# A change to a kernel

A Trainium2 kernel in raw Bass. Each change is traced through the code before it is run; then its result is given, and at the end why.

## The inputs

From the reference program:

~~~python
D_MODEL = 1024
BATCH = 1
SEQ = 256
DEPTH = 4
CHUNK = 64
N_MIXERS = 3
A_HEADS = 16
A_HEAD_DIM = D_MODEL // A_HEADS
A_LEFT_CHUNKS = 8
A_BAND = (A_LEFT_CHUNKS + 1) * CHUNK
A_REL_CLIP = 128
B_HEADS = 4
B_KEY_DIM = D_MODEL // 2
B_VAL_DIM = D_MODEL
B_HK = B_KEY_DIM // B_HEADS
B_HV = B_VAL_DIM // B_HEADS
B_GATE_RANK = 16
B_GATE_TAU = 16.0
C_HEADS = 8
C_HEAD_DIM = D_MODEL // (2 * C_HEADS)
C_Q_BLOCK = 128
T5_BUCKETS = 32
T5_MAX_DIST = 128
FFN_HIDDEN = ((8 * D_MODEL + 3 * 256 - 1) // (3 * 256)) * 256
DN_ALPHA = (2.0 * DEPTH) ** 0.25
DN_BETA = (8.0 * DEPTH) ** -0.25
N_A = (DEPTH + 2) // 3
N_B = (DEPTH + 1) // 3
N_C = DEPTH // 3
LN_EPS = 1e-5
RMS_EPS = 1e-6
DEPTH_2 = 1
N_MEM = 256
A_HEADS_2 = 8
A_HEAD_DIM_2 = 64
A_WIDTH = A_HEADS_2 * A_HEAD_DIM_2
IDX_HEADS = 8
IDX_DIM = 64
TOPK_MAX = 256
Q_BLOCK = 128
CONV_WIDTH = 512
CONV_K = 3
X_HEADS = 4
X_HEAD_DIM = D_MODEL // X_HEADS
D_FF = 2816
ROPE_THETA = 10000.0
EPS = 1e-6
_drawn_inputs = setup_inputs
def setup_inputs(seed=0):
    out = dict(first_inputs(seed))
    for name, value in second_inputs(seed + 1).items():
        if name != "x":
            out[name + "_2"] = value
    return out
def setup_inputs(seed=0):
    import zlib
    import numpy as np
    out = dict(_drawn_inputs(seed))
    spreads = {}
    factors = {'a_rel_bias': 4.552,
     'b_b_g': 3.72,
     'b_g_norm': 6.476,
     'c_lam_q2': 3.849,
     'c_lam_k2': 2.903,
     'c_g_norm': 7.308,
     'ffn2_pre_g_2': 2.928,
     'ffn2_post_g_2': 4.27}
    for name, (base, spread) in spreads.items():
        noise = np.random.default_rng([zlib.crc32(name.encode()), seed]).standard_normal(out[name].shape)
        drawn = base * np.exp(spread * noise) if base else spread * noise
        out[name] = __import__('jax').numpy.asarray(drawn.astype(out[name].dtype))
    for name, factor in factors.items():
        out[name] = (out[name] * factor).astype(out[name].dtype)
    return out
~~~

## The kernel

This version passes the check below. Parts that the changes do not touch are left out, as marked.

~~~python
import math
from contextlib import ExitStack
import numpy as np
import concourse.bass as bass
from concourse import mybir
F32 = mybir.dt.float32
F32R = mybir.dt.float32r
ALU = mybir.AluOpType
ACT = mybir.ActivationFunctionType
AX = mybir.AxisListType
P = 128
D = 1024
S = 256
NB = S // P
KD = D // P
CH = 64
# ... lines 17 to 29 left out
A_H = 16
C_H = 8
# ... lines 32 to 38 left out
HEADS = (0, 2, 1, 3)
# ... lines 40 to 43 left out
    def next(self, *events):
        self.count += self.step
        for event in events:
            if self.counting:
                assert event not in self.value, event
                self.value[event] = self.count
            assert self.value[event] == self.count, event
        return self.sem, self.step
    def at(self, event):
        return self.sem, (self.value.get(event, 1) if self.counting else self.value[event])
# ... lines 54 to 66 left out
def build_program(nc, ins, out):
    with ExitStack() as ctx:
# ... lines 69 to 75 left out
        psum_full = signal("psum_full")
        turned = signal("turned")
        w_hi_full = signal("w_hi_full")
        x_hi_full = signal("x_hi_full")
        act_step = signal("act_step")
        w_lo_full = signal("w_lo_full")
        x_lo_full = signal("x_lo_full")
        dve_step = signal("dve_step")
        pool_step = signal("pool_step")
# ... lines 85 to 103 left out
        xT = [sbuf("xT_hi", [P, KD, S], F32R), sbuf("xT_lo", [P, KD, S], F32R)]
        ident = sbuf("ident", [P, P])
# ... lines 106 to 111 left out
        bank = [ctx.enter_context(nc.psum_tensor(f"bank{i}", [P, 1024], F32)) for i in range(4)]
        def half(i):
            return bank[i // 2][:, 512 * (i % 2):512 * (i % 2) + 512]
        units, first = [], {}
        def unit(w, row0, rows, c0, cols):
            src = w[row0:row0 + rows, c0:c0 + cols].rearrange("(t p) c -> p t c", p=P)
            units.append((src, rows // P, cols))
        def units_cols(w, c0, n, rows=D):
            for c in range(n):
                unit(w, 0, rows, c0 + c * 256, 256)
        def units_rows(w, rows, c0=0):
# ... lines 123 to 134 left out
        for st in STAGES:
# ... lines 136 to 146 left out
            elif st == "c":
                units_qkv(ins["c_w_qkv"][0])
                units_rows(ins["c_w_o"][0], D)
            elif st[0] == "f":
                w = ins["ffn_w_gate_up"][int(st[1])]
                units_ffn(w, 0, w, FF, ins["ffn_w_down"][int(st[1])])
            elif st[0] == "g":
                n = f"ffn{st[1]}"
                units_ffn(ins[f"{n}_w1_2"][0], 0, ins[f"{n}_w3_2"][0], 0, ins[f"{n}_w2_2"][0])
            elif st == "d":
                w = ins["w_in_2"][0]
                units_rows(w, D, 0)
                unit(w, 0, D, 1024, 200)
# ... lines 160 to 167 stand in the diff
                units_cols(w, 0, 4)
                units_rows(w, D, D)
                units_cols(ins["xattn_w_q_2"][0], 0, 4)
                units_rows(ins["xattn_w_o_2"][0], D)
        def parts(n):
            _, tiles, cols = units[n]
            return [x[n % SPLIT_SLOTS][:, 0:tiles * cols].rearrange("p (t c) -> p t c", c=cols) for x in (w_hi, w_lo)]
        def unit_halves(n):
            _, tiles, cols = units[n]
            return slice(0, tiles // 2 * cols), slice(tiles // 2 * cols, tiles * cols)
# ... lines 178 to 202 left out
        class Gla:
            def __init__(self, scope):
                arr = lambda name, shape: sbuf(f"b_{name}", shape, scope=scope)
                self.qT, self.kT = arr("qT", [P, 4, S]), arr("kT", [P, 4, S])
                self.v, self.rs = arr("v", [P, NB, D]), arr("silu_r", [P, NB, D])
                self.z, self.la, self.t1 = arr("gate", [P, 4, S]), arr("log_a", [P, 4, S]), arr("tmp", [P, 4, S])
                self.keep = arr("keep", [P, S])
                self.dec = arr("decay", [P, 4, S // CH])
                self.kd = arr("k_dec", [P, NB, 4, P])
                self.state = arr("state", [P, 2, 4, 256])
                self.g1, self.g2, self.bg = arr("g1", [P, KD, 16]), arr("g2", [16, 512]), arr("bg", [P, 4])
                self.low = arr("low", [16, S])
                self.gn = arr("gn", [P, 256])
        class Dsa:
            def __init__(self, scope):
                arr = lambda name, shape, dt=F32: sbuf(f"d_{name}", shape, dt, scope)
# ... lines 219 to 225 stand in the diff
                self.aT = [arr(f"oT_{k}", [P, 4, S], F32R) for k in ("hi", "lo")]
                self.top8 = arr("top8", [P, 8])
                self.cw = arr("conv_w", [P, 4, 3])
                self.sig = arr("sig_ga", [P, KD, S])
                self.relu = self.soft.p[:, 1]
                flat = self.rope[:, :, :].rearrange("p b n -> p (b n)")
                self.gate_b = flat[:, 0:4 * S].rearrange("p (t n) -> p t n", n=S)
                self.gate_c = flat[:, 4 * S:4 * S + 4 * (S + 2)].rearrange("p (t n) -> p t n", n=S + 2)
                self.sigb = work[:, :, :].rearrange("p b d -> p (b d)").rearrange("p (t n) -> p t n", n=S)
        class Cross:
            def __init__(self, scope):
                arr = lambda name, shape, dt=F32: sbuf(f"x_{name}", shape, dt, scope)
                self.mT = [arr("memT_hi", [P, KD, S], F32R), arr("memT_lo", [P, KD, S], F32R)]
# ... lines 239 to 241 left out
        at = {}
        mem_scope = ExitStack()
        for st in STAGES:
# ... lines 245 to 270 left out
        acc = [[half(2 * b + c) for c in range(2)] for b in range(NB)]
        closing = {}
        for st in STAGES:
# ... lines 274 to 283 left out
        before = dict(zip(STAGES, ("in", *STAGES[:-1])))
# ... lines 285 to 300 left out
        def with_fills(jobs, start, fills):
            left = list(start)
# ... lines 303 to 314 left out
        order_d = with_fills(4, [("F", i) for i in range(14, 28)], lambda n, left: {-2: 1, -1: 4}.get(n, 2))
        jobs_gb = [(g, b) for g in range(4) for b in range(NB)]
        jobs_bg = [(b, g) for b in range(NB) for g in range(2)]
        def tensor_program(e):
# ... lines 319 to 321 left out
                for k in banks:
                    for s, event in emptied[k]:
                        e.wait_ge(*s.at(event))
                    emptied[k] = []
            def take(u, t):
                part = u, 2 * t // units[u][1]
# ... lines 328 to 345 stand in the diff
                    width = min(512, cols - 512 * c)
                    if width <= 0:
                        continue
                    for t in range(tiles):
                        if later and t == 4:
                            later()
                        take(u, t)
                        for i, (ai, wi) in enumerate(PASSES):
                            mm = e.matmul(psums[c][:, 0:width], x[ai][:, k0 + t, b * P:(b + 1) * P], w[wi][:, t, 512 * c:512 * c + width],
                                          start=opens and t == 0 and i == 0, stop=closes and t == tiles - 1 and i == 2)
                if events:
                    mm.then_inc(*psum_full.next(*events))
            def turn(src, key, banks, tiles, ready):
                for q in range(0, tiles, 4):
                    n = min(4, tiles - q)
                    bk = banks[(q // 4) % len(banks)]
# ... lines 362 to 364 left out
                    for j in range(n):
                        tr = e.transpose(half(bk)[:, j * P:(j + 1) * P], src[:, (q + j) * P:(q + j + 1) * P], ident[:, :])
                    tr.then_inc(*turned.next((key, q // 4)))
# ... lines 368 to 378 left out
            def x_ready(st, b, q):
                e.wait_ge(*x_lo_full.at(((before[st], b), q)))
            def ext_products(*keys):
                for key in keys:
                    bk = ext_bank[key]
                    e.wait_ge(*tables_full[key].at(key))
                    clear(bk)
                    if key == "c":
                        mm = e.matmul(half(bk)[0:C_H, :], tab_c, sel_c, start=True, stop=True)
                    else:
                        for k, n in enumerate((P, P, 1)):
                            mm = e.matmul(half(bk)[0:A_H, :], tab_a[int(key[1])][0:n, k, :], sel_a[0:n, k, :], start=k == 0, stop=k == 2)
                    mm.then_inc(*psum_full.next(("ext", key)))
                    emptied[bk] = [(dve_step, ("ext", key))]
            def opening(st, x, ready, second, evacuated):
                u0 = first[st] if st != "x" else first[st] + 4
                clear(0, 1)
                for s in range(4):
                    if s % 2 == 0:
                        ready(0, s // 2)
                    if s == 3:
                        second()
                    rows(u0 + s, x, 0, 2 * s, acc[0], s == 0, s == 3, [(st, "open", 0)] if s == 3 else [])
                clear(2, 3)
                for s in range(4):
                    if s % 2 == 0:
                        ready(1, s // 2)
                    rows(u0 + s, x, 1, 2 * s, acc[1], s == 0, s == 3, [("unit", u0 + s)] + [(st, "open", 1)] * (s == 3))
                for b in range(NB):
                    for c in range(2):
                        emptied[2 * b + c] = [(evacuated(c), (st, "v", b, c))]
            def close(st, x, ready, done=(), between=()):
                u0, total, base = closing[st]
                psums = [[half(base + 2 * b + c) for c in range(2)] for b in range(NB)]
                tail = tail_of(st)
                between = list(between)
                if not done:
                    clear(*range(base, base + 4))
                for s in range(total):
                    if s not in tail and (s, 1) not in done:
                        for b in range(NB):
                            ready(s, b)
                            rows(u0 + s, x, b, 2 * s, psums[b], s == 0, False, [("unit", u0 + s)] if b else [])
                left = [[s for s in tail if (s, b) not in done] for b in range(NB)]
                for c in range(2):
                    for s in left[0]:
                        ready(s, 0)
                        rows(u0 + s, x, 0, 2 * s, psums[0], s == 0, s == total - 1, [(st, "acc", 0, c)] if s == left[0][-1] else [], [c])
                for c in range(2):
                    for s in left[1]:
                        if between:
                            between.pop(0)()
                        if c == 1 and s == left[1][-1]:
                            if st != STAGES[-1]:
                                hand_on(st, 0)
                        ready(s, 1)
                        rows(u0 + s, x, 1, 2 * s, psums[1], s == 0, s == total - 1,
                             [("unit", u0 + s)] * c + [(st, "acc", 1, c)] * (s == left[1][-1]), [c])
                for b in range(NB):
                    for c in range(2):
                        emptied[base + 2 * b + c] = [(dve_step, (st, "freed", b, c))]
            def ffn(st):
                f, u0 = at[st], first[st]
                for b in range(NB):
                    x_ready(st, b, 0)
                    clear(2 * b, 2 * b + 1)
                    for k in range(4):
                        ps = half(2 * b + k % 2)[:, 256 * (k // 2):256 * (k // 2) + 256]
                        names = [("unit", u0 + k)] if b else []
                        if k >= 2:
                            names.append((st, "gu"[k - 2], b))
                        rows(u0 + k, xT, b, 0, [ps], True, True, names, later=(lambda: x_ready(st, b, 1)) if k == 0 else None)
# ... lines 451 to 464 left out
                def ready(s, b):
                    if s < 2:
                        e.wait_ge(*x_lo_full.at(((st, "late", 1), 0)))
                    else:
                        e.wait_ge(*x_lo_full.at((st, "h", s)))
                close(st, f.hT, ready)
            def turn_p(st, n, slots, blocks):
                soft = at[st].soft
                e.wait_ge(*dve_step.at((st, "p", n)))
                for kb in range(blocks):
                    clear(6 + kb)
                    for i in range(slots):
                        tr = e.transpose(half(6 + kb)[:, i * P:(i + 1) * P], soft.p[:, n % 2, i, kb * P:(kb + 1) * P], ident[:, :])
                    tr.then_inc(*turned.next((st, "p", n, kb)))
                    emptied[6 + kb] = [(act_step, (st, "pT", n, kb))]
            def heads_to_rows(st, n, b, values_of):
                ps = half(6)[:, 0:2 * P].rearrange("p (t n) -> p t n", n=P)
                for sl in range(4):
                    pos = slice(64 * (HEADS[sl] % 2), 64 * (HEADS[sl] % 2) + 64)
                    for kb in range(b + 1):
                        mm = e.matmul(ps[pos, HEADS[sl] // 2, :], values_of(kb, HEADS[sl]), at[st].soft.pT[:, n % 2, kb, sl, :],
                                      start=kb == 0, stop=kb == b)
                mm.then_inc(*psum_full.next((st, "values", n)))
                emptied[6] = [(x_lo_full, (st, "o", n))]
            def mixer_ac(st):
# ... lines 490 to 498 left out
                def out_ready(s, b):
                    e.wait_ge(*x_lo_full.at(((st, "o", 2 * s + b), 0) if st == "c" else (st, "o", 2 * s + b)))
                for what, n in order_qk:
# ... lines 502 to 505 left out
                    elif what == "score":
# ... lines 507 to 510 left out
                        for sl in range(4):
# ... lines 512 to 515 left out
                            mm = e.matmul(half(4 + sl // 2)[:, 256 * (sl % 2):256 * (sl % 2) + nk],
# ... lines 517 to 521 left out
                    elif what == "values":
# ... lines 523 to 530 left out
                        if st == "c":
                            for q in range(2):
                                for kb in range(b + 1):
                                    mm = e.matmul(half(6)[:, q * P:(q + 1) * P], a.soft.pT[:, n % 2, kb, q, :],
# ... lines 535 to 548 left out
            def mixer_b():
# ... lines 550 to 558 left out
                for k in range(KD):
                    mm = e.matmul(half(4)[0:16, 0:S], m.g1[:, k, :], xf[:, k, :], start=k == 0, stop=k == KD - 1)
# ... lines 561 to 567 left out
                for h in range(4):
                    mm = e.matmul(bank[3][:, 256 * h:256 * h + 256], m.g2[:, h * P:(h + 1) * P], m.low[:, :], start=True, stop=True)
# ... lines 570 to 583 left out
                for b in range(NB):
                    clear(4 + b)
                    for h in range(4):
                        tr = e.transpose(half(4 + b)[:, h * P:(h + 1) * P], m.kT[:, h, b * P:(b + 1) * P], ident[:, :])
                    tr.then_inc(*turned.next((st, "kd", b)))
                    emptied[4 + b] = [(act_step, (st, "kd", b))]
                def chunk_kv(n):
# ... lines 591 to 596 left out
                    for h in range(4):
                        mm = e.matmul(bank[2 + n % 2][:, 256 * h:256 * h + 256], m.kd[at_rows, b, h, :], m.v[at_rows, b, 256 * h:256 * h + 256],
                                      start=True, stop=True)
                    mm.then_inc(*psum_full.next((st, "kv", n)))
                    emptied[b0] = emptied[b0 + 1] = [(dve_step, (st, "state", n))]
                def readout(n):
# ... lines 603 to 608 left out
                    for h in range(4):
                        mm = e.matmul(bank[b][at_rows, 256 * h:256 * h + 256], m.qT[:, h, n * CH:(n + 1) * CH], m.state[:, n % 2, h, :],
                                      start=True, stop=True)
                    mm.then_inc(*psum_full.next((st, "read", n)))
# ... lines 613 to 625 left out
                def ready(s, b):
                    e.wait_ge(*x_lo_full.at(((st, "o", b), 1)))
                close(st, xT, ready)
            def mixer_d():
                st, m, u0 = "d", at["d"], first["d"]
                opening(st, xT, lambda b, q: x_ready(st, b, q), lambda: hand_on(before[st], 1), lambda c: act_step)
                for b in range(NB):
                    clear(4 + b)
                    rows(u0 + 4, xT, b, 0, [half(4 + b)], True, True, [(st, "rest", b)] + ([("unit", u0 + 4)] if b else []))
                    emptied[4 + b] = [(act_step, (st, "rest", b))]
                def step(i):
                    c = i // 2
                    half_F(u0 + 5 + c, i % 2, xT, 0, c % 4)
                    if i % 2:
                        emptied[c % 4] = [(dve_step if c in (10, 11) else act_step, (st, "F", c))]
                def to_features(b):
                    e.wait_ge(*dve_step.at((st, "rope", b)))
                    for k, c0 in enumerate((0, 640)):
                        clear(4 + k)
                        for t in range(4):
# ... lines 646 to 655 stand in the diff
                to_features(0)
                step(4)
                step(5)
                to_features(1)
                e.wait_ge(*act_step.at((st, "k", 1, 1)))
                i = 6
                for b in range(NB):
                    nk = P * (b + 1)
                    for g in range(2):
                        clear(4, 5)
                        for sl in range(4):
                            h = 4 * g + HEADS[sl]
                            pos = slice(64 * (h % 2), 64 * (h % 2) + 64)
                            mm = e.matmul(half(4 + sl // 2)[:, 256 * (sl % 2):256 * (sl % 2) + nk], m.qiT[pos, h // 2, b * P:(b + 1) * P], m.kiT[pos, 0:nk],
                                          start=True, stop=True)
                        mm.then_inc(*psum_full.next((st, "index", b, g)))
# ... lines 672 to 676 left out
                for what, n in order_d:
# ... lines 678 to 682 left out
                    if what == "score":
                        clear(4, 5)
                        for sl in range(4):
                            h = 4 * g + HEADS[sl]
                            pos = slice(64 * (h % 2), 64 * (h % 2) + 64)
                            mm = e.matmul(half(4 + sl // 2)[:, 256 * (sl % 2):256 * (sl % 2) + nk], m.qaT[pos, h // 2, b * P:(b + 1) * P], m.kaT[pos, 0:nk],
                                          start=True, stop=True)
                        mm.then_inc(*psum_full.next((st, "score", n)))
                        emptied[4] = emptied[5] = [(dve_step, (st, "minus max", n, 3))]
                    elif what == "turn":
                        turn_p(st, n, 4, b + 1)
                    elif what == "values":
                        clear(6)
                        e.wait_ge(*act_step.at((st, "pT", n, b)))
                        heads_to_rows(st, n, b, lambda kb, h: m.proj[:, kb, 576:640])
# ... lines 698 to 715 stand in the diff
                uo = closing[st][0]
                e.wait_ge(*x_lo_full.at((("mem", 1, 4), 0)))
                for c in range(4):
                    for i in range(2):
                        half_F(u0 + c, i, m.mT, 0, c)
                    emptied[c] = [(act_step, (st, "k", c))]
                hand_on("d", 1)
# ... lines 723 to 725 left out
                for what, n in order_x:
                    if what == "F":
                        half_F(u0 + 8 + n // 2, n % 2, xT, 0, (n // 2) % 4)
# ... lines 729 to 731 left out
                    if what == "out":
                        s, b = n
                        e.wait_ge(*x_lo_full.at((st, "o", 2 * (s // 2) + b)))
# ... lines 735 to 739 left out
                    if what == "score":
                        e.wait_ge(*act_step.at((st, "q", 2 * g + 1)))
                        clear(4)
                        for q in range(2):
                            for k in range(2):
                                mm = e.matmul(half(4)[:, 256 * q:256 * q + 256], m.qT[:, 4 * g + 2 * q + k, b * P:(b + 1) * P], m.kT[:, 4 * g + 2 * q + k, :],
                                              start=k == 0, stop=k == 1)
                        mm.then_inc(*psum_full.next((st, "score", n)))
# ... lines 748 to 750 left out
                    elif what == "values":
# ... lines 752 to 755 left out
                        for q in range(2):
                            for d in range(2):
                                for kb in range(2):
                                    c0 = 256 * (2 * g + q) + d * P
                                    mm = e.matmul(half(5)[:, (2 * q + d) * P:(2 * q + d + 1) * P], m.v[:, kb, c0:c0 + P], m.soft.pT[:, n % 2, kb, q, :],
                                                  start=kb == 0, stop=kb == 1)
                        mm.then_inc(*psum_full.next((st, "values", n)))
                        emptied[5] = [(x_lo_full, (st, "o", n))]
                def ready(s, b):
                    e.wait_ge(*x_lo_full.at((st, "o", 2 * (s // 2) + b)))
# ... lines 766 to 779 left out
        def scalar_program(e):
            split = [0]
            def hi_to(n):
                while split[0] <= min(n, len(units) - 1):
                    u = split[0]
                    if u >= SPLIT_SLOTS:
                        e.wait_ge(*psum_full.at(("unit", u - SPLIT_SLOTS)))
                    e.wait_ge(*raw_full[u % RAW_SLOTS].at(u))
                    for k, sl in enumerate(unit_halves(u)):
                        e.activation(w_hi[u % SPLIT_SLOTS][:, sl], raw[u % RAW_SLOTS][:, sl], ACT.Copy).then_inc(*w_hi_full.next((u, k)))
                    split[0] += 1
            def turned_hi(dst, block, key, tiles, t0, banks, gain=None):
                for q in range(0, tiles, 4):
                    n = min(4, tiles - q)
                    ps = half(banks[(q // 4) % len(banks)])[:, 0:n * P].rearrange("p (t n) -> p t n", n=P)
                    hi = dst[0][:, t0 + q:t0 + q + n, block * P:(block + 1) * P]
# ... lines 796 to 822 left out
            def close(st, between=()):
                u0, total, _ = closing[st]
                tail = tail_of(st)
                for s in range(total):
                    if s not in tail and st not in began:
                        hi_to(u0 + s + 4)
                gather(st, 0, 0)
                gather(st, 0, 1)
                finish(st, 0)
                for step in between:
                    step()
                gather(st, 1, 0)
                if st != STAGES[-1]:
                    hand_on(st, 0)
                last = u0 + total + 3
                hi_to(last - len(tail) + 1)
                gather(st, 1, 1)
                hi_to(last - len(tail) + 2)
                finish(st, 1)
                hi_to(last)
# ... lines 843 to 942 left out
            def mixer_b():
# ... lines 944 to 975 left out
                def q_out(c):
                    e.wait_ge(*psum_full.at(("unit", u0 + 10 + c)))
                    e.activation(m.qT[:, 2 * c:2 * c + 2, :], half(c).rearrange("p (m n) -> p m n", n=S), ACT.Copy, scale=P ** -0.5).then_inc(*act_step.next((st, "q", c)))
                    hi_to(u0 + 14 + c)
                q_out(0)
                for b in range(NB):
                    e.wait_ge(*turned.at((st, "kd", b)))
                    e.activation(m.kd[:, b, :, :], half(4 + b).rearrange("p (h n) -> p h n", n=P), ACT.Copy).then_inc(*act_step.next((st, "kd", b)))
# ... lines 984 to 994 left out
            def mixer_d():
                st, m, u0 = "d", at["d"], first["d"]
                hand_on(before[st], 1)
                def evacuate(b):
                    e.wait_ge(*psum_full.at((st, "open", b)))
                    for c in range(2):
                        e.activation(m.proj[:, b, 512 * c:512 * c + 512], acc[b][c], ACT.Copy).then_inc(*act_step.next((st, "v", b, c)))
                opening_units(st, evacuate)
                hi_to(u0 + 8)
                for b in range(NB):
                    e.wait_ge(*psum_full.at((st, "rest", b)))
                    e.activation(m.proj[:, b, 1024:1224], half(4 + b)[:, 0:200], ACT.Copy).then_inc(*act_step.next((st, "rest", b)))
                def step(i):
# ... lines 1008 to 1010 left out
                    ps = half(c % 4).rearrange("p (m n) -> p m n", n=S)
                    if c not in (10, 11):
                        e.wait_ge(*psum_full.at(("unit", u0 + 5 + c)))
                        q = c % 4
                        if c < 8:
                            a = e.activation((m.sig, m.sigb)[c // 4][:, 2 * q:2 * q + 2, :], ps, ACT.Sigmoid)
                        elif c < 10:
                            a = e.activation(m.gate_c[:, 2 * (c - 8):2 * (c - 8) + 2, 2:S + 2], ps, ACT.Copy)
                        else:
                            a = e.activation(m.gate_b[:, 2 * (c - 12):2 * (c - 12) + 2, :], ps, ACT.Copy)
# ... lines 1021 to 1031 stand in the diff
                    for k, dst in enumerate((m.kaT, m.kiT)):
                        e.wait_ge(*turned.at((st, "k", b, k)))
                        e.activation(dst[:, b * P:(b + 1) * P], half(6 + k)[:, 0:P], ACT.Copy).then_inc(*act_step.next((st, "k", b, k)))
                for i in range(4):
                    step(i)
                to_features(0)
# ... lines 1038 to 1060 left out
                for what, n in order_d:
# ... lines 1062 to 1064 left out
                    b, g = jobs_bg[n]
                    if what == "score":
                        exps(st, n, 4, P * (b + 1))
                    elif what == "turn":
                        copy_pT(st, n, 4, b + 1)
                    elif what == "values":
# ... lines 1071 to 1084 stand in the diff
                close(st, [lambda b=b, t0=t0: mem_turned(b, t0) for b in range(NB) for t0 in (0, 4)])
            def mixer_x():
                st, m, u0 = "x", at["x"], first["x"]
                uo = closing[st][0]
                for c in range(4):
                    e.wait_ge(*psum_full.at(("unit", u0 + c)))
                    e.activation(m.kT[:, 2 * c:2 * c + 2, :], half(c).rearrange("p (m n) -> p m n", n=S), ACT.Copy).then_inc(*act_step.next((st, "k", c)))
                    hi_to(u0 + c + 4)
                hand_on("d", 1)
                opening_units(st, lambda b: None)
                for what, n in order_x:
                    if what == "F":
                        if n % 2:
                            c = n // 2
                            e.wait_ge(*psum_full.at(("unit", u0 + 8 + c)))
                            e.activation(m.qT[:, 2 * c:2 * c + 2, :], half(c % 4).rearrange("p (m n) -> p m n", n=S), ACT.Copy).then_inc(*act_step.next((st, "q", c)))
# ... lines 1101 to 1114 left out
            e.dma_start(sel_c, ins["c_sel_t5"]).then_inc(*tables_full["c"].next())
            e.dma_start(tab_c, ins["t5_table"]).then_inc(*tables_full["c"].next("c"))
# ... lines 1117 to 1136 left out
        def vector_program(e):
            split = [0]
            def own():
                e.wait_ge(*dve_step.last())
            def lo_to(n):
                while split[0] <= min(n, len(units) - 1):
                    u = split[0]
                    for k, sl in enumerate(unit_halves(u)):
                        h, l = w_hi[u % SPLIT_SLOTS][:, sl], w_lo[u % SPLIT_SLOTS][:, sl]
                        e.wait_ge(*w_hi_full.at((u, k)))
                        e.tensor_tensor(l, raw[u % RAW_SLOTS][:, sl], h.bitcast(F32), ALU.subtract).then_inc(*w_lo_full.next((u, k)))
                    split[0] += 1
            def lower(lo, src, hi, event):
                e.wait_ge(*x_hi_full.at(event))
                e.tensor_tensor(lo, src, hi.bitcast(F32), ALU.subtract).then_inc(*x_lo_full.next(event))
            def turned_lo(dst, block, key, tiles, t0, banks, gain=None):
                for q in range(0, tiles, 4):
                    n = min(4, tiles - q)
                    ps = half(banks[(q // 4) % len(banks)])[:, 0:n * P].rearrange("p (t n) -> p t n", n=P)
                    hi = dst[0][:, t0 + q:t0 + q + n, block * P:(block + 1) * P]
                    lo = dst[1][:, t0 + q:t0 + q + n, block * P:(block + 1) * P]
# ... lines 1158 to 1180 left out
            def gained(st, b, c):
                ps = half(closing[st][2] + 2 * b + c)
# ... lines 1183 to 1244 left out
            def close(st, between=()):
                u0, total, _ = closing[st]
                tail = tail_of(st)
                for s in range(total):
                    if s not in tail and st not in began:
                        lo_to(u0 + s + 4)
                gather(st, 0, 0)
                gather(st, 0, 1)
                finish(st, 0)
                for step in between:
                    step()
                gather(st, 1, 0)
                if st != STAGES[-1]:
                    hand_on(st, 0)
                last = u0 + total + 3
                lo_to(last - len(tail) + 1)
                gather(st, 1, 1)
                lo_to(last - len(tail) + 2)
                finish(st, 1)
                lo_to(last)
# ... lines 1265 to 1452 left out
            def mixer_d():
# ... lines 1454 to 1457 left out
                def step(i):
# ... lines 1459 to 1461 left out
                    if c in (10, 11):
                        dst = m.gate_c[:, 2 * (c - 10):2 * (c - 10) + 2, 2:S + 2]
# ... lines 1464 to 1467 left out
                def rope(b):
# ... lines 1469 to 1471 left out
                    for c0, nh in ((0, 9), (640, 9)):
                        src = m.proj[:, b, c0:c0 + 64 * nh].rearrange("p (h a n) -> p h a n", a=2, n=32)
                        dst = m.rope[:, b, c0:c0 + 64 * nh].rearrange("p (h a n) -> p h a n", a=2, n=32)
# ... lines 1475 to 1485 left out
                def top_keys(b):
# ... lines 1487 to 1497 left out
                    e.scalar_tensor_tensor(m.mask[:, b, 0:nk], m.mask[:, b, 0:nk], MASKED, m.causal[:, b, 0:nk],
                                           op0=ALU.add, op1=ALU.add).then_inc(*dve_step.next((st, "mask", b)))
# ... lines 1500 to 1505 left out
                for b in range(NB):
# ... lines 1507 to 1509 left out
                    e.wait_ge(*pool_step.at(("mem rsqrt", b)))
                    e.tensor_scalar(mem[:, b, :], mem[:, b, :], col, None, ALU.mult).then_inc(*dve_step.next(("mem", b)))
                i = 6
                for b in range(NB):
# ... lines 1514 to 1516 left out
                    for g in range(2):
                        e.wait_ge(*act_step.at((st, "relu", b, g)))
                        for sl in range(4):
                            wv = m.proj[:, b, 1216 + 4 * g + HEADS[sl]:1217 + 4 * g + HEADS[sl]]
                            own()
                            e.scalar_tensor_tensor(sc[:, 0:nk], m.relu[:, sl, 0:nk], wv, sc[:, 0:nk], op0=ALU.mult,
                                                   op1=ALU.add).then_inc(*dve_step.next(*([(st, "index", b, g)] if sl == 3 else [])))
# ... lines 1524 to 1546 left out
                e.wait_ge(*pool_step.at((st, "pad")))
                zc = m.qiT
                for k in range(4):
                    own()
                    e.tensor_scalar(zc[:, k, :], m.gate_c[:, k, 0:S], m.cw[:, k, 0:1], None, ALU.mult).then_inc(*dve_step.next())
                    for j in (1, 2):
                        own()
                        e.scalar_tensor_tensor(zc[:, k, :], m.gate_c[:, k, j:j + S], m.cw[:, k, j:j + 1], zc[:, k, :],
                                               op0=ALU.mult, op1=ALU.add).then_inc(*dve_step.next())
                own()
                e.wait_ge(*act_step.at((st, "F", 13)))
                e.tensor_tensor(zc[:, :, :], zc[:, :, :], m.gate_b[:, :, :], ALU.mult).then_inc(*dve_step.next((st, "conv")))
# ... lines 1559 to 1580 stand in the diff
                close(st, [lambda b=b, t0=t0: mem_turned(b, t0) for b in range(NB) for t0 in (0, 4)])
            def mixer_x():
                st, m, u0 = "x", at["x"], first["x"]
                uo = closing[st][0]
                lo_to(u0 + 7)
                hand_on("d", 1)
                def evacuate(b):
                    e.wait_ge(*psum_full.at((st, "open", b)))
                    for c in range(2):
                        e.tensor_copy(m.v[:, b, 512 * c:512 * c + 512], acc[b][c]).then_inc(*dve_step.next((st, "v", b, c)))
                opening_units(st, evacuate)
                for what, n in order_x:
# ... lines 1593 to 1602 left out
                    if what == "score":
                        if n == 0:
                            e.wait_ge(*pool_step.at((st, "none")))
# ... lines 1606 to 1628 left out
        def pool_program(e):
            def rsqrt(col, mean, event):
                e.wait_ge(*dve_step.at(mean))
                e.tensor_tensor(col, col, minus_half[:, 0:col.shape[1]], ALU.pow).then_inc(*pool_step.next(event))
# ... lines 1633 to 1641 left out
            def mask_bias(st):
                for b in range(NB):
                    c0 = b * P + P * (b + 1) - CH
                    e.wait_ge(*bias_full.at(st))
                    e.wait_ge(*pool_step.last())
                    ms = e.memset(at[st].bias[P - CH:P, :, c0:c0 + CH], MASKED)
                    ms.then_inc(*pool_step.next(*([(st, "bias")] * b)))
            e.memset(minus_half[:, :], -0.5).then_inc(*pool_step.next("half"))
            e.wait_ge(*pool_step.at("half"))
            for st in STAGES:
# ... lines 1652 to 1658 left out
                if st == "b":
                    keep = at[st].keep
                    e.wait_ge(*psum_full.at((before[st], "acc", 1, 1)))
                    e.wait_ge(*pool_step.last())
                    e.memset(keep[:, :], 1.0).then_inc(*pool_step.next())
                    e.wait_ge(*pool_step.last())
                    e.memset(keep[:, :].rearrange("p (n c) -> p n c", c=CH)[:, :, 0:1], 0.0).then_inc(*pool_step.next((st, "keep")))
                    for b in range(NB):
                        rsqrt(stats[:, b, 0:4], (st, "o mean", b), (st, "o rsqrt", b))
                if st == "x":
                    e.wait_ge(*psum_full.at((before[st], "acc", 1, 1)))
                    e.wait_ge(*pool_step.last())
                    e.memset(at[st].none[:, :], 0.0).then_inc(*pool_step.next((st, "none")))
                if st == "d":
                    m = at[st]
                    e.wait_ge(*act_step.at((st, "q", 1, 1)))
                    e.wait_ge(*act_step.at((st, "k", 1, 1)))
                    e.wait_ge(*pool_step.last())
# ... lines 1677 to 1682 stand in the diff
            loaded = [0]
            def loads_to(n):
                while loaded[0] <= min(n, len(units) - 1):
                    u = loaded[0]
                    src, tiles, cols = units[u]
                    if u >= RAW_SLOTS:
# ... lines 1689 to 1691 left out
            def gains(st):
# ... lines 1693 to 1696 left out
                if st in layer_norms:
# ... lines 1698 to 1700 left out
                    e.dma_start(gain_g[:, :], broadcast_row(ins[f"{name}_g"][i], D)).then_inc(*gain_g_full.next(st))
                    if prev != "in":
                        e.wait_ge(*dve_step.at((prev, "out", 1, 1)))
                    e.dma_start(gain_b[:, :], broadcast_row(ins[f"{name}_b"][i], D)).then_inc(*gain_b_full.next(st))
                else:
                    e.wait_ge(*dve_step.at((prev, "centred" if prev in layer_norms else "gained", 1, 1)))
                    e.dma_start(gain_g[:, :], broadcast_row(ins[post_norms[st][0]][0], D)).then_inc(*gain_g_full.next(st))
                    if st in pre_norms:
                        e.wait_ge(*dve_step.at((prev, "out" if prev in layer_norms else "pre", 1, 1)))
                        e.dma_start(gain_b[:, :], broadcast_row(ins[pre_norms[st]][0], D)).then_inc(*gain_b_full.next(st))
            def bias(st):
# ... lines 1712 to 1716 left out
                for b in range(NB):
                    nk = P * (b + 1)
                    for n, (head, slot, dims) in enumerate(groups):
                        src = bass.AP(tensor=ext_dram[key].tensor, offset=head * REL + S - b * P - P, ap=[[1, P], dims, [1, nk]])
                        done = [st] if b == 1 and n == len(groups) - 1 else []
                        e.dma_start(at[st].bias[:, slot:slot + heads, b * P:b * P + nk], src).then_inc(*bias_full.next(*done))
            e.dma_start(ident[:, :], ins["c_ident"]).then_inc(*ident_full.next(0))
# ... lines 1724 to 1727 left out
            for k, name in enumerate(pre_names):
                e.dma_start(pre_gain[name][:, :], ins[name]).then_inc(*columns_full.next(*(["all"] if k == 1 else [])))
            for st in STAGES:
                prev = before[st]
                loads_to(first[st] + 5)
                if st != "a0":
                    e.wait_ge(*psum_full.at((prev, "acc", 1, 1)))
                if st in ("a0", "a1", "c"):
                    bias(st)
                if st == "c":
                    a = at[st]
                    e.dma_start(a.gn[:, :], broadcast_row(ins["c_g_norm"][0], P)).then_inc(*lam_full.next())
                    for k, n in enumerate(("c_lam_q1", "c_lam_k1", "c_lam_q2", "c_lam_k2")):
                        e.dma_start(a.lam4[:, k, :], broadcast_row(ins[n][0], 64)).then_inc(*lam_full.next(*(["all"] if k == 3 else [])))
                if st == "b":
                    m = at[st]
                    e.dma_start(m.g1[:, :, :], ins["b_w_g1"][0].rearrange("(t p) n -> p t n", p=P)).then_inc(*gla_full.next())
# ... lines 1745 to 1803 left out
    ins = {n: nc.dram_tensor(n, a.shape, mybir.dt.from_np(a.dtype), kind="ExternalInput").ap() for n, a in arrays.items()}
# ... lines 1805 to 1808 left out
~~~

## The check

Each version is built for the chip and then run in the instruction-level simulator with its race detector on. The run must end, and the outputs must be finite and agree with the reference within bounds. A version can fail by a data race, a semaphore race, a deadlock, NaN or inf, wrong values, a read of memory that it has not written, or a refusal by the build. The simulator fills memory that was never written with NaN and refuses most reads of bytes that still belong to an earlier tile.

## Change 1, to the kernel above

~~~diff
--- before.py
+++ after.py
@@ -160,8 +160,9 @@
                 units_cols(w, 2760, 8)
                 units_cols(w, 1736, 4)
                 units_cols(w, 1224, 2)
-                units_cols(ins["w_a_out_2"][0], 0, 4, 512)
-                units_cols(ins["w_b_out_2"][0], 0, 4, 512)
+                for name in ("w_a_out_2", "w_b_out_2"):
+                    for c0 in (0, 512):
+                        unit(ins[name][0], 0, 512, c0, 512)
                 units_rows(ins["w_out_2"][0], D)
             else:
                 w = ins["xattn_w_kv_2"][0]
@@ -219,7 +220,6 @@
                 self.proj, self.rope = arr("proj", [P, NB, 1224]), arr("rope", [P, NB, 1216])
                 self.cs, self.causal = arr("cos_sin", [P, NB, 64]), arr("causal", [P, NB, S])
                 self.qaT, self.qiT = arr("qaT", [P, 4, S]), arr("qiT", [P, 4, S])
-                self.kk = arr("kk", [P, NB, 2 * P])
                 self.kaT, self.kiT = arr("kaT", [P, S]), arr("kiT", [P, S])
                 self.score, self.left, self.mask = arr("score", [P, NB, S]), arr("left", [P, S]), arr("mask", [P, NB, S])
                 self.soft = Soft("d", scope)
@@ -328,18 +328,20 @@
                 if part not in split_seen:
                     split_seen.add(part)
                     e.wait_ge(*w_lo_full.at(part))
-            def half_F(u, m, x, k0, bk):
+            def half_F(u, m, x, k0, bk, *events):
                 w, (_, tiles, cols) = parts(u), units[u]
-                if m == 0:
+                if m % 2 == 0:
                     clear(bk)
                 ps = half(bk).rearrange("p (m n) -> p m n", n=S)
                 for t in range(tiles):
                     take(u, t)
                     for i, (wi, ai) in enumerate(PASSES):
-                        mm = e.matmul(ps[:, m, :], w[wi][:, t, m * P:(m + 1) * P], x[ai][:, k0 + t, :],
+                        mm = e.matmul(ps[:, m % 2, :], w[wi][:, t, m * P:(m + 1) * P], x[ai][:, k0 + t, :],
                                       start=t == 0 and i == 0, stop=t == tiles - 1 and i == 2)
                 if m == cols // P - 1:
-                    mm.then_inc(*psum_full.next(("unit", u)))
+                    events += (("unit", u),)
+                if events:
+                    mm.then_inc(*psum_full.next(*events))
             def rows(u, x, b, k0, psums, opens, closes, events, halves=(0, 1), later=None):
                 w, (_, tiles, cols) = parts(u), units[u]
                 for c in halves:
@@ -646,10 +648,11 @@
                             tr = e.transpose(half(4 + k)[:, t * P:(t + 1) * P], m.rope[:, b, c0 + t * P:c0 + (t + 1) * P], ident[:, :])
                         tr.then_inc(*turned.next((st, "q", b, k)))
                         emptied[4 + k] = [(act_step, (st, "q", b, k))]
-                    e.wait_ge(*act_step.at((st, "kk", b)))
-                    for k in range(2):
+                    for k, c0 in enumerate((512, 1152)):
                         clear(6 + k)
-                        e.transpose(half(6 + k)[:, 0:P], m.kk[:, b, k * P:(k + 1) * P], ident[:, :]).then_inc(*turned.next((st, "k", b, k)))
+                        for q in range(2):
+                            tr = e.matmul(half(6 + k)[64 * q:64 * q + 64, 0:P], m.rope[:, b, c0:c0 + 64], ident[:, :], start=True, stop=True)
+                        tr.then_inc(*turned.next((st, "k", b, k)))
                         emptied[6 + k] = [(act_step, (st, "k", b, k))]
                 for i in range(4):
                     step(i)
@@ -698,18 +701,18 @@
                 e.wait_ge(*x_lo_full.at((st, "o", 3)))
                 for c in range(4):
                     for i in range(2):
-                        half_F(u0 + 19 + c, i, m.aT, 0, c)
+                        half_F(u0 + 19 + c // 2, 2 * (c % 2) + i, m.aT, 0, c, *[(st, "a", c)] * i)
                     emptied[c] = [(dve_step, (st, "ya", c))]
                 e.wait_ge(*x_lo_full.at((st, "conv")))
                 for c in range(4):
                     for i in range(2):
-                        half_F(u0 + 23 + c, i, xT, 4, c)
+                        half_F(u0 + 21 + c // 2, 2 * (c % 2) + i, xT, 4, c, *[(st, "b", c)] * i)
                     emptied[c] = [(dve_step, (st, "yb", c))]
                 x = at["x"]
                 def mem_turn(b, t0):
                     turn(mem[:, b, t0 * P:(t0 + 4) * P], ("mem", b, t0), (2 * b + t0 // 4,), 4, [[(dve_step, ("mem", b))]])
                 def ready(s, b):
-                    e.wait_ge(*x_lo_full.at((st, "merged", min(s, 2))))
+                    e.wait_ge(*x_lo_full.at((st, "merged", s)))
                 close(st, xT, ready, between=[lambda b=b, t0=t0: mem_turn(b, t0) for b in range(NB) for t0 in (0, 4)])
             def mixer_x():
                 st, m, u0 = "x", at["x"], first["x"]
@@ -1021,11 +1024,6 @@
                         a.then_inc(*act_step.next((st, "F", c)))
                     hi_to(u0 + 9 + c)
                 def to_features(b):
-                    e.wait_ge(*dve_step.at((st, "rope", b)))
-                    for k, c0 in enumerate((512, 1152)):
-                        for q in range(2):
-                            a = e.activation(m.kk[:, b, k * P + 64 * q:k * P + 64 * q + 64], m.rope[:, b, c0:c0 + 64], ACT.Copy)
-                    a.then_inc(*act_step.next((st, "kk", b)))
                     for k, dst in enumerate((m.qaT, m.qiT)):
                         e.wait_ge(*turned.at((st, "q", b, k)))
                         e.activation(dst[:, :, b * P:(b + 1) * P], half(4 + k).rearrange("p (t n) -> p t n", n=P), ACT.Copy).then_inc(*act_step.next((st, "q", b, k)))
@@ -1071,14 +1069,13 @@
                         values_hi(st, n, m.aT[0][:, 2 * g:2 * g + 2, b * P:(b + 1) * P], half(6)[:, 0:2 * P].rearrange("p (t n) -> p t n", n=P))
                 e.wait_ge(*dve_step.at((st, "conv")))
                 e.activation(xT[0][:, 4:8, :], m.qiT[:, :, :], ACT.Copy).then_inc(*x_hi_full.next((st, "conv")))
-                for c in range(8):
-                    hi_to(u0 + 23 + c)
-                    if c in (4, 5, 7):
-                        k = c - 4
-                        for q in ((k,) if k < 2 else (2, 3)):
-                            e.wait_ge(*dve_step.at((st, "y", q)))
-                            a = e.activation(xT[0][:, 2 * q:2 * q + 2, :], m.sigb[:, 2 * q:2 * q + 2, :], ACT.Copy)
-                        a.then_inc(*x_hi_full.next((st, "merged", min(k, 2))))
+                hi_to(u0 + 24)
+                for c in range(4):
+                    sl = slice(2 * c, 2 * c + 2)
+                    e.wait_ge(*pool_step.at((st, "y", c)))
+                    e.activation(xT[0][:, sl, :], m.sigb[:, sl, :], ACT.Copy).then_inc(*x_hi_full.next((st, "merged", c)))
+                    if c % 2:
+                        hi_to(u0 + 25 + c // 2)
                 gain = pre_gain["mem_g_2"]
                 def mem_turned(b, t0):
                     turned_hi(at["x"].mT, b, ("mem", b, t0), 4, t0, (2 * b + t0 // 4,), gain[:, t0:t0 + 4])
@@ -1559,22 +1556,22 @@
                 lower(xT[1][:, 4:8, :], zc[:, :, :], xT[0][:, 4:8, :], (st, "conv"))
                 for c in range(4):
                     dst = m.sig[:, 2 * c:2 * c + 2, :]
-                    e.wait_ge(*psum_full.at(("unit", u0 + 19 + c)))
+                    e.wait_ge(*psum_full.at((st, "a", c)))
                     e.tensor_tensor(dst, dst, half(c).rearrange("p (m n) -> p m n", n=S), ALU.mult).then_inc(*dve_step.next((st, "ya", c)))
-                    lo_to(u0 + 23 + c)
+                    if c % 2:
+                        lo_to(u0 + 23 + c // 2)
+                def merged_lo(c):
+                    sl = slice(2 * c, 2 * c + 2)
+                    lower(xT[1][:, sl, :], m.sigb[:, sl, :], xT[0][:, sl, :], (st, "merged", c))
                 for c in range(4):
                     dst = m.sigb[:, 2 * c:2 * c + 2, :]
-                    e.wait_ge(*psum_full.at(("unit", u0 + 23 + c)))
+                    e.wait_ge(*psum_full.at((st, "b", c)))
                     e.tensor_tensor(dst, dst, half(c).rearrange("p (m n) -> p m n", n=S), ALU.mult).then_inc(*dve_step.next((st, "yb", c)))
-                    own()
-                    e.tensor_tensor(dst, dst, m.sig[:, 2 * c:2 * c + 2, :], ALU.add).then_inc(*dve_step.next((st, "y", c)))
-                    if c != 2:
-                        e.wait_ge(*x_hi_full.at((st, "merged", min(c, 2))))
-                        for q in ((c,) if c < 2 else (2, 3)):
-                            sl = slice(2 * q, 2 * q + 2)
-                            d = e.tensor_tensor(xT[1][:, sl, :], m.sigb[:, sl, :], xT[0][:, sl, :].bitcast(F32), ALU.subtract)
-                        d.then_inc(*x_lo_full.next((st, "merged", min(c, 2))))
-                    lo_to(u0 + 27 + c)
+                    if c:
+                        merged_lo(c - 1)
+                    if c % 2:
+                        lo_to(u0 + 25 + c // 2)
+                merged_lo(3)
                 gain = pre_gain["mem_g_2"]
                 def mem_turned(b, t0):
                     turned_lo(at["x"].mT, b, ("mem", b, t0), 4, t0, (2 * b + t0 // 4,), gain[:, t0:t0 + 4])
@@ -1677,6 +1674,10 @@
                     e.memset(m.gate_c[:, :, 0:2], 0.0).then_inc(*pool_step.next((st, "pad")))
                     for b in range(NB):
                         rsqrt(stats[:, b, 16:17], ("mem mean", b), ("mem rsqrt", b))
+                    for c in range(4):
+                        dst = m.sigb[:, 2 * c:2 * c + 2, :]
+                        e.wait_ge(*dve_step.at((st, "yb", c)))
+                        e.tensor_tensor(dst, dst, m.sig[:, 2 * c:2 * c + 2, :], ALU.add).then_inc(*pool_step.next((st, "y", c)))
                 for b in range(NB):
                     norm(st, b)
         def sync_program(e):
~~~

### Trace

1. The hunks in order.
- Units of "d": `w_a_out_2` and `w_b_out_2` become two units each of 512 rows by 512 columns, where there were four each of 256 columns.
- `Dsa`: `kk` is dropped.
- `half_F`: the bank half is now `m % 2`, and extra events can be raised on `psum_full`.
- `to_features` on TensorE: the transposes of `kk` become two matmuls against `ident` into banks 6 and 7, partitions 0-63 and 64-127.
- TensorE tail of `mixer_d`: units u0+19..22, events `(st, "a", c)` and `(st, "b", c)`, `ready` on `merged, s`.
- ScalarE `to_features`: the four `kk` copies and their event go.
- ScalarE tail: `hi_to` calls renumbered; four `merged` copies into `xT[0]`, each after `pool_step` `y, c`.
- VectorE tail: new waits on `a`/`b` events, the add is removed, and `merged_lo(c)` runs one step behind.
- Pool: the add `sigb += sig`, four times.

2. Unit sizes. A 512-row unit has 4 tiles; 4 * 512 = 2048 elements, equal to the 8 * 256 of a `units_cols` unit of D rows. `unit_halves` gives 0:1024 and 1024:2048, and `take` asks for part `2 * t // 4`, so 0, 0, 1, 1. The slots hold it.

3. Numbering. Units of "d": u0..3 (rows), u0+4 (200 columns), u0+5..12, u0+13..16, u0+17..18, then a_out u0+19, 20, b_out u0+21, 22, and w_out from u0+23. The loops use `u0 + 19 + c // 2` and `u0 + 21 + c // 2`: c = 0, 1 give 19 (21), c = 2, 3 give 20 (22). These agree. The computation of `closing` and the body of `loads_to` are left out.

4. `half_F` by hand. For c = 1, m is 2 then 3. At m = 2, `m % 2 == 0` clears bank 1, and output goes to `ps[:, 0, :]`; at m = 3 to `ps[:, 1, :]`, with weights columns 384:512. `cols // P - 1` is 3, so events are `(st, "a", 1)` and `("unit", u0+19)` on one increment. For c = 0, i = 1 the event is only `(st, "a", 0)`; for i = 0 there is none. Old callers have m in 0, 1 and cols 256, unchanged. Each output's first matmul has start, and its accumulation is finished before the next one opens in the bank, so clearing the bank's bits harms nothing.

5. Key features without `kk`. Does the matmul give the same layout? `lhsT` is `m.rope[:, b, 512:576]`, [128, 64], against `ident`: the output is [64, 128], the transpose, written at partitions 0-63 and again at 64-127. The Trainium skill's tensor page says the output's start partition picks the column tile; 0 and 64 are legal. `start=True` on q = 1 clears only its own quadrants. The old wait for `rope` lived in ScalarE too, but TensorE has `e.wait_ge(*dve_step.at((st, "rope", b)))` at the head of its own `to_features`. ScalarE reads only PSUM there, after `turned` `k`. Matmuls complete in order, so the increment on q = 1 covers q = 0. This closes.

6. Pool's add. Operands `m.sigb` and `m.sig` are SBUF, fp32, legal for GpSimd. Does `sig` have `ya` when read? VectorE raises `ya, c` before `yb, c` on the same `dve_step`, so the count for `yb, c` includes it. `sigb` is written by VectorE at `yb, c`, which Pool waits for; the four slices are disjoint. VectorE no longer touches slice c after `yb, c`, except to read it in `merged_lo(c)`, which waits for `x_hi_full` merged c, itself after `y, c`. This closes.

7. Is there a cycle? The last F step has c = 13, so ScalarE has reached `hi_to(u0 + 22)`. Its close pattern (`u0 + s + 4`) indicates four slots. `hi_to(u0 + 24)` then needs units u0+19 and 20, finished by the "a" products, which need `ya` only for later clears. VectorE's `lo_to(u0 + 23)` and `lo_to(u0 + 24)` follow `ya` 1 and 3, and need those splits. ScalarE then waits `y, 0`, from `yb, 0`, from `(st, "b", 0)`, from TensorE with u0+21 already split. VectorE at c = 1 does `yb, 1`, then `merged_lo(0)`, then `lo_to(u0 + 25)`, which needs ScalarE past `y, 1`; `yb, 1` is already issued. At c = 3, `lo_to(u0 + 26)` needs ScalarE past `y, 3`, from `yb, 3`, issued. No cycle in the printed lines.

8. What does `xT` hold while the merges are written? ScalarE writes conv's high part: `e.activation(xT[0][:, 4:8, :], m.qiT[:, :, :], ACT.Copy)`, VectorE the low part into `xT[1][:, 4:8, :]`. Every "b" product reads all four of these tiles: `half_F(u0 + 21 + c // 2, 2 * (c % 2) + i, xT, 4, c, ...)` with `x[ai][:, k0 + t, :]`, k0 = 4, t = 0..3. This holds for c = 0, 1, 2 and 3.

9. Merge writes: c = 0 writes tiles 0:2 and c = 1 tiles 2:4. Their earlier readers are the F products with `xT` as the full input, finished before unit u0+19 ended, for which ScalarE waited. c = 2 writes tiles 4:6, the first half of conv. c = 3 writes 6:8.

10. Is merge 2 on ScalarE ordered after the last reader, the c = 3 "b" product? Its wait is `pool_step.at((st, "y", 2))`. Pool raised that after `dve_step` `yb, 2`. VectorE raised that after `psum_full.at((st, "b", 2))`, the increment on c = 2's last matmul. Other ScalarE waits before it: `hi_to(u0 + 25)` needs unit u0+21, whose event comes with c = 1. None reaches `(st, "b", 3)` or `("unit", u0+22)`. TensorE's c = 3 needs only `clear(3)`, that is `ya, 3`, and follows c = 2 at once: 2 * 4 * 3 = 24 matmuls reading tiles 4..7 of `xT[0]` and `xT[1]`. Nothing holds ScalarE back from writing `xT[0][:, 4:6, :]` during them. The removed code copied quarters 2 and 3 together, after `y` 3, which implied the last "b" unit was complete; that guard is gone.

11. The low side: `merged_lo(2)` runs after `yb, 3`, which waits for `(st, "b", 3)`, so it is ordered. Merge 3 on ScalarE waits `y, 3`, ordered too. Only the high copy of merge 2 is exposed.

12. Weighing. Shapes, engine operands, banks and the wait graph close on the printed lines. The write of `xT[0][:, 4:6, :]` against the reads by the c = 3 "b" matmuls has no ordering edge on any schedule, and a race detector working on ordering would flag it. Wrong values would be only a consequence of the same overlap. The forecast is a data race on `xT[0]` between ScalarE and TensorE.

Verdict before the run: it fails with a data race (chance of passing: 4 in 100).

### Result

The version failed with a data race.

~~~text
RaceCondition: Single-core race (core 0)
WRITE(xT_hi) without proper synchronization with prior op READ(xT_hi) which is PE instruction #10538, but this WRITE is only synchronized with PE instructions through #10523.
Prior Instruction I-12643 :  PE Matmult out=[dt.float32@bank1_set+768:[[1024, 128], [1, 256]]] in=[dt.float32r@xT_hi_set+1024:[[2048, 128], [1, 256]], dt.float32r@w_lo3_set+384:[[2048, 128], [1, 128]]] start_tensor_calc=False stop_tensor_calc=False tile_size=(128, 128) tile_position=(0, 0) 
Current Instruction I-17056 : ACT Activation wait:S[pool_step]>=47 out=[dt.float32r@xT_hi_set+1024:[[2048, 128], [1, 512]]] in=[dt.float32@work_set+1024:[[2048, 128], [1, 512]], 0, 1, 0] func=ActivationFunctionType.Copy  update:S[x_hi_full]++1
~~~

## Trying a fix

Step 10 found this. The ACT write at xT_hi+1024, width 512, is merge 2; PE #10538 reads that offset into bank1+768, the c = 3, m = 3 product. Synchronization stops at #10523. A repair must make merge 2 wait for unit u0+22 on ScalarE, the exposed writer.

~~~diff
--- before.py
+++ after.py
@@ -1074,4 +1074,6 @@
                     sl = slice(2 * c, 2 * c + 2)
                     e.wait_ge(*pool_step.at((st, "y", c)))
+                    if c == 2:
+                        e.wait_ge(*psum_full.at((st, "b", 3)))
                     e.activation(xT[0][:, sl, :], m.sigb[:, sl, :], ACT.Copy).then_inc(*x_hi_full.next((st, "merged", c)))
                     if c % 2:
~~~

The increment for `(st, "b", 3)` sits on the last matmul that reads tiles 4 to 7, so both later high copies follow every reader. The new wait closes no cycle: that product needs `ya` 3 and the splits of u0+22, all issued before merge 2, and VectorE reaches `yb` 3 without merge 2. The remaining risk is a second fault in left-out loading or closing lines that this race hid. Chance of passing: 88 in 100.

The patched version passed the check.

The run confirms that the ordering fault is gone and that no second one appears; the patched version was not run on a chip. The patch cures the race. It gives up only the overlap of merge 2's high copy with the c = 3 products. The cause's "A repair must make merge 2 wait for unit u0+22 on ScalarE" is too strong: the same wait in Pool, before it raises `(st, "y", 2)`, would reach ScalarE through `pool_step`.

## Why change 1 failed

The deciding rule comes from the message and the code: a write needs an ordering, direct or through other engines' waits, after the last earlier read of its bytes on another engine. Before the change, `hi_to(u0 + 23 + c)` at c = 7 stood ahead of both upper copies; with the likely four slots it waited for u0+26, the last old "b" unit.

The Trainium skill's architecture page says that engines synchronize only through semaphores, so on a chip products could take merged data for conv data.

The trace in hindsight. The forecast was right, and step 10 decided it: ScalarE's wait reaches only `(st, "b", 2)`. One statement in step 10 is false: "The removed code copied quarters 2 and 3 together, after `y` 3". There the copy of quarter 2 waited only for `y` 2 among the `y` events; what likely protected it was the slot wait inside `hi_to`.

Step 7 inferred the four slots from a pattern, as `SPLIT_SLOTS` is left out. Step 3 left `closing` and `loads_to` open. The patched version keeps the units, `half_F`, the key matmuls and Pool's add, so the check accepts them together; nothing about the chip is settled by that.

To carry over. When a copy into a buffer is split into finer pieces or its slot waits are renumbered, trace each piece's wait back to the last reader of the bytes it overwrites. Count waits hidden in helpers such as `hi_to` as guards that the renumbering may drop.
